# A change to a kernel

A Trainium2 kernel in Tile. Each change is traced through the code before it is run; then its result is given, and at the end why.

## The inputs

From the reference program:

~~~python
D_MODEL = 1024
BATCH = 1
SEQ = 256
DEPTH = 1
HEAD_DIM = 64
NSA_HEADS = 8
NSA_KV_GROUPS = 2
NSA_REP = NSA_HEADS // NSA_KV_GROUPS
CMP_BLOCK = 32
CMP_STRIDE = 16
CMP_HIDDEN = 128
SLC_BLOCK = 64
SLC_TOP = 16
NSA_WINDOW = 512
NSA_QBLOCK = 64
FORCE_SCORE = 1.0e4
DIL_CONFIGS = ((128, 1), (512, 4), (2048, 16))
DIL_GROUPS = 3
DIL_HEADS_PER_GROUP = 4
DIL_HEADS = DIL_GROUPS * DIL_HEADS_PER_GROUP
DIL_QBLOCK = 128
D_FF = 2816
CONV_WIDTH = 3
RMS_EPS = 1e-6
NEG_INF = -1e30
D_IN = (NSA_HEADS * HEAD_DIM + 6 * NSA_KV_GROUPS * HEAD_DIM + 3 * NSA_HEADS
        + 3 * DIL_HEADS * HEAD_DIM + 2 * D_MODEL)
kernel_name = "hybrid_nsa_dilated_gated_merge"
_drawn_inputs = setup_inputs
def setup_inputs(seed: int = 0) -> dict:
    key = jax.random.key(seed)
    ks = jax.random.split(key, 20)
    f = jnp.float32
    dh = HEAD_DIM
    def nrm(k, shape, scale):
        return jax.random.normal(k, shape, f) * scale
    return {
        "x": jax.random.normal(ks[0], (BATCH, SEQ, D_MODEL), f),
        "g_mix": 1.0 + nrm(ks[1], (DEPTH, D_MODEL), 0.01),
        "w_in": nrm(ks[2], (DEPTH, D_MODEL, D_IN), D_MODEL ** -0.5),
        "pe_cmp_k": nrm(ks[3], (DEPTH, CMP_BLOCK, dh), 0.1),
        "w_cmp_k1": nrm(ks[4], (DEPTH, CMP_BLOCK * dh, CMP_HIDDEN), (CMP_BLOCK * dh) ** -0.5),
        "w_cmp_k2": nrm(ks[5], (DEPTH, CMP_HIDDEN, dh), CMP_HIDDEN ** -0.5),
        "pe_cmp_v": nrm(ks[6], (DEPTH, CMP_BLOCK, dh), 0.1),
        "w_cmp_v1": nrm(ks[7], (DEPTH, CMP_BLOCK * dh, CMP_HIDDEN), (CMP_BLOCK * dh) ** -0.5),
        "w_cmp_v2": nrm(ks[8], (DEPTH, CMP_HIDDEN, dh), CMP_HIDDEN ** -0.5),
        "w_proj_nsa": nrm(ks[9], (DEPTH, NSA_HEADS * dh, D_MODEL), (NSA_HEADS * dh) ** -0.5),
        "w_proj_dil": nrm(ks[10], (DEPTH, DIL_HEADS_PER_GROUP * dh, D_MODEL), (DIL_HEADS_PER_GROUP * dh) ** -0.5),
        "w_out": nrm(ks[11], (DEPTH, D_MODEL, D_MODEL), D_MODEL ** -0.5),
        "g_ffn": 1.0 + nrm(ks[12], (DEPTH, D_MODEL), 0.01),
        "w_up": nrm(ks[13], (DEPTH, D_MODEL, 2 * D_FF), D_MODEL ** -0.5),
        "conv_w": nrm(ks[14], (DEPTH, CONV_WIDTH, D_FF), CONV_WIDTH ** -0.5),
        "conv_b": nrm(ks[15], (DEPTH, D_FF), 0.01),
        "w_down": nrm(ks[16], (DEPTH, D_FF, D_MODEL), D_FF ** -0.5),
        "g_final": 1.0 + nrm(ks[17], (D_MODEL,), 0.01),
    }
def setup_inputs(seed=0):
    import zlib
    import numpy as np
    out = dict(_drawn_inputs(seed))
    spreads = {}
    factors = {'g_mix': 8.0,
     'pe_cmp_k': 8.0,
     'pe_cmp_v': 9.743,
     'g_ffn': 30.866,
     'conv_b': 41.613,
     'g_final': 33.064}
    for name, (base, spread) in spreads.items():
        noise = np.random.default_rng([zlib.crc32(name.encode()), seed]).standard_normal(out[name].shape)
        drawn = base * np.exp(spread * noise) if base else spread * noise
        out[name] = __import__('jax').numpy.asarray(drawn.astype(out[name].dtype))
    for name, factor in factors.items():
        out[name] = (out[name] * factor).astype(out[name].dtype)
    return out
~~~

## The kernel

This version passes the check below. Parts that the changes do not touch are left out, as marked.

~~~python
from contextlib import ExitStack
import numpy as np
import concourse.bass as bass
import concourse.bacc as bacc
import concourse.masks as masks
import concourse.tile as tile
from concourse import mybir
from concourse.bass_utils import run_bass_kernel_spmd
F32 = mybir.dt.float32
F32R = mybir.dt.float32r
I32 = mybir.dt.int32
AF = mybir.ActivationFunctionType
OP = mybir.AluOpType
PSUM = bass.MemoryType.PSUM
S = 256
D = 1024
# ... lines 17 to 21 left out
BIG = 1e30
UW = 2240
SLOPE_A = [float(s) for s in (2.0 ** (-8.0 * np.arange(1, 9) / 8)).astype(np.float32)]
SLOPE_B = [float(s) for s in (2.0 ** (-8.0 * np.arange(1, 13) / 12)).astype(np.float32)]
INS = ["x", "g_mix", "w_in", "pe_cmp_k", "w_cmp_k1", "w_cmp_k2", "pe_cmp_v", "w_cmp_v1", "w_cmp_v2",
       "w_proj_nsa", "w_proj_dil", "w_out", "g_ffn", "w_up", "conv_w", "conv_b", "w_down", "g_final"]
def blocks(w):
    def kc(m, *rng):
        m = m.reshape(m.shape[0] // 128, 128, m.shape[1]).transpose(1, 0, 2)
# ... lines 31 to 41 stand in the diff
            b += [kc(wu, (c, c + 256)) for c in (j * 256, DFF + j * 256)]
        if j >= LAG:
            b.append(kc(wd[(j - LAG) * 256:(j - LAG + 1) * 256], (0, D)))
    return [m.reshape(128, -1) for m in b]
def small(w):
    def t(v):
        return v.reshape(-1, 128).T
    return np.concatenate([t(w["g_mix"]), t(w["g_ffn"]), t(w["conv_b"]), t(w["conv_w"]), t(w["pe_cmp_k"]),
                           t(w["pe_cmp_v"]), w["w_cmp_k2"][0], w["w_cmp_v2"][0]], axis=1)
class Unit:
    def __init__(self, n, mm, evac=None, split=None, pre=None):
        self.n, self.mm, self.evac, self.split, self.pre = n, mm, evac, split, pre
        self.raw = self.hi = self.lo = None
def build(ctx, tc, a, out):
    nc = tc.nc
    V, A, P, T = nc.vector, nc.scalar, nc.gpsimd, nc.tensor
    const = ctx.enter_context(tc.tile_pool(name="const", bufs=1))
    wraw = ctx.enter_context(tc.tile_pool(name="wraw", bufs=3))
    wsp = ctx.enter_context(tc.tile_pool(name="wsp", bufs=3))
    ps = ctx.enter_context(tc.tile_pool(name="ps", bufs=2, space=PSUM))
    ctx.enter_context(tc.manual_schedule())
    def pd(shape, tag="d"):
        return ps.tile([128] + shape, F32, name="ps_" + tag, tag=tag, bufs=1 if tag == "s" else 2)
    xT = const.tile([128, 8, S], F32, name="xT")
# ... lines 66 to 73 left out
    units = []
# ... lines 75 to 89 left out
    def parts(groups, w_stationary=True, start=True, stop=True):
        banks = set()
        for (bank, po, ks) in groups:
            for (wh, wl, xh, xl) in ks:
                for x in (xh, xl):
                    l, r = (wh, x) if w_stationary else (x, wh)
                    T.matmul(po, l, r, start=start and bank not in banks, stop=False, skip_group_check=True)
                    banks.add(bank)
        for (bank, po, ks) in groups:
            for n, (wh, wl, xh, xl) in enumerate(ks):
                l, r = (wl, xh) if w_stationary else (xh, wl)
                T.matmul(po, l, r, start=False, stop=stop and n == len(ks) - 1, skip_group_check=True)
    def w3(u, k):
        n = u.n // k
        return (u.hi[:, :u.n].rearrange("p (k c) -> p k c", k=k),
                u.lo[:, :u.n].rearrange("p (k c) -> p k c", k=k))
# ... lines 106 to 115 left out
    def mean_sq(acc, tag):
        p = pd([2], tag)
        for t in range(2):
            T.matmul(p[:, t:t + 1], acc[:, t * 128:(t + 1) * 128], inv_d, start=True, stop=True)
        return p
    def rstd_of(p, name):
        rs = const.tile([128, 2], F32, name=name)
        V.tensor_scalar(rs, p, EPS, None, op0=OP.add)
        P.tensor_tensor(out=rs, in0=rs, in1=nhalf, op=OP.pow)
        return rs
# ... lines 126 to 136 left out
    att = st.enter_context(tc.tile_pool(name="att", bufs=1))
    qa = att.tile([128, 4, S], F32, name="qa")
    Vn = att.tile([128, 2, 280], F32, name="Vn")
    qb = att.tile([128, 6, S], F32, name="qb")
    kb = att.tile([128, 6, S], F32, name="kb")
    vb = att.tile([128, 2, 3, 256], F32, name="vb")
    QS = att.tile([128, 8, S], F32R, name="QS")
    KH = att.tile([128, 2, 2, S], F32R, name="KH")
    KL = att.tile([128, 2, S], F32R, name="KL")
    XC = att.tile([128, 4, 520], F32R, name="XC", tag="MB")
    gates = att.tile([128, 2, 24], F32, name="gates")
    oah = att.tile([128, 4, S], F32R, name="oah")
    oal = att.tile([128, 4, S], F32R, name="oal")
    obh = att.tile([128, 2, S], F32R, name="obh")
    obl = att.tile([128, 2, S], F32R, name="obl")
    rt = {}
    def mmT(u, tiles, k, xh, xl, tag="d"):
        p = pd([len(tiles), S], tag)
        wh, wl = w3(u, k)
        parts([(0, p[:, i], [(wh[:, kt, c * 128:c * 128 + 128], wl[:, kt, c * 128:c * 128 + 128], xh[:, kt], xl[:, kt])
                             for kt in range(k)]) for i, c in enumerate(tiles)])
# ... lines 158 to 165 stand in the diff
            for n in chunks:
                for q, (l, r) in enumerate(((wh, hTh), (wl, hTh), (wh, hTl))):
                    for i in range(2):
                        for kt in range(k0, k0 + n):
                            T.matmul(u.p[:, i], l[:, kt, i * 128:i * 128 + 128], r[:, kt],
# ... lines 171 to 176 stand in the diff
        if 2 * n <= 512:
# ... lines 178 to 187 stand in the diff
    xr = {}
    def ev_cmp(u):
        R = rt["R"]
        t = att.tile([128, 2, 2, 128], F32, name="E", tag="E", bufs=2)
        f = att.tile([128, 4, 256], F32, name="PT", tag="PT", bufs=2)
        for i in range(2):
            p = u.p[:, i].rearrange("p (s two) -> p two s", two=2)
            Rv = R.rearrange("p (s two) -> p two s", two=2)
            for g in range(2):
                for par in range(2):
                    V.tensor_tensor(out=t[par * 64:par * 64 + 64, i, g, :], in0=p[g * 64:g * 64 + 64, par],
                                    in1=Rv[g * 64:g * 64 + 64, par], op=OP.mult)
            for hf in range(2):
                P.tensor_tensor(out=f[:, 2 * i + hf].rearrange("p (c m) -> p c m", m=8),
                                in0=t[:, i].rearrange("p g (c m) -> p (g c) m", m=8),
                                in1=peT[:, None, i * 16 + hf * 8:i * 16 + hf * 8 + 8].to_broadcast([128, 32, 8]),
                                op=OP.add)
        xr["f"] = f
    def split_cmp(i):
        f = xr["f"][:, 2 * i:2 * i + 2]
        hi, lo = XC[:, 2 * i:2 * i + 2, 0:256], XC[:, 2 * i:2 * i + 2, 256:512]
        A.activation(hi, f, AF.Copy)
        V.tensor_sub(lo, f, XC.bitcast(F32)[:, 2 * i:2 * i + 2, 0:256])
    units.append(Unit(2048, mm_chunks((2, 2, 2, 2)), ev_cmp))
    def ev_k(dst, lo, n=2, scale=None):
        def f(u):
            if scale is None:
                V.tensor_tensor(out=dst[:, lo:lo + n], in0=u.p, in1=bc(rt["R"], n), op=OP.mult)
# ... lines 216 to 221 stand in the diff
        for g in range(2):
            h = slice(g * 64, g * 64 + 64)
            o = slice(64 - g * 64, 128 - g * 64)
# ... lines 225 to 231 stand in the diff
            r = u.raw[:, i * 1024:i * 1024 + 1024].rearrange("p (m c) -> p m c", m=8)
            A.activation(d[:, :, 0], r, AF.Copy)
            V.tensor_sub(d[:, :, 1], r, dst.bitcast(F32)[:, :2048].rearrange("p (m h c) -> p m h c", m=8, h=2)[:, :, 0])
# ... lines 235 to 241 stand in the diff
                o = (m // 8) * 8 + m % 8
                x = XC[:, 2 * i + m // 8, o:o + 505:8]
                T.matmul(p[0:64, i].rearrange("p h c -> p (h c)"), x, w[:, m % 8], start=m == 0, stop=m == 15,
                         skip_group_check=True)
        return f
    def ev_v(u):
        for t in range(2):
            A.activation(Vn[:, t, :], u.p[t], AF.Copy, scale=rt["rs"][:, t:t + 1])
        A.activation(gates, Vn[:, :, 256:280], AF.Exp, scale=-1.0)
# ... lines 251 to 258 stand in the diff
            for g in range(2):
                h = slice(g * 64, g * 64 + 64)
                o = slice(64 - g * 64, 128 - g * 64)
                q = slice(g * 4 + 2 * i, g * 4 + 2 * i + 2)
# ... lines 263 to 270 stand in the diff
        units.append(Unit(2048, mm_plain, ev_k(kb, 2 * i)))
    def ev_vb(i):
        def f(u):
            for t in range(2):
                A.activation(vb[:, t, i, :], u.p[t], AF.Copy, scale=rt["rs"][:, t:t + 1])
        return f
    for i in range(3):
        units.append(Unit(2048, lambda u: mm_nat(u, 256), ev_vb(i)))
    ML = {}
    def ev_ml(i):
        def f(u):
            ab = i // 4
            if i % 4 == 0:
                ML[ab] = att.tile([128, 8, S], F32, name="ML%d" % ab, tag="MA" if ab == 0 else "MB")
            ev_k(ML[ab], 2 * (i % 4))(u)
# ... lines 286 to 324 stand in the diff
            V.tensor_tensor(out=x, in0=x, in1=u.p, op=OP.add)
            for k in range(2):
                split_x(2 * c + k, G2)
            if c == 0:
                rt["sqs"] = att.tile([128, 4, 2, S], F32, name="sqs", tag="MA")
            sq = rt["sqs"][:, c]
            P.tensor_tensor(out=sq, in0=x, in1=x, op=OP.mult)
            if c:
                P.tensor_tensor(out=sq, in0=sq, in1=rt["sq"], op=OP.add)
            rt["sq"] = sq
            if c == 3:
                rt["acc2"] = const.tile([128, S], F32, name="acc2")
                P.tensor_tensor(out=rt["acc2"], in0=sq[:, 0], in1=sq[:, 1], op=OP.add)
        return f
    for c in range(4):
        units.append(Unit(2048, mm_out, ev_out(c)))
    ffn = {}
    def ev_u(j):
        def f(u):
            f_ = ffn["pool"]
            U = f_.tile([128, 2, S + 2], F32, name="U", tag="U", bufs=2)
            V.memset(U[:, :, 0:2], 0.0)
            V.tensor_tensor(out=U[:, :, 2:], in0=u.p, in1=bc(rt["R2"], 2), op=OP.mult)
            C = f_.tile([128, 2, S], F32, name="C", tag="C", bufs=2)
            for c in range(2):
                t = 2 * j + c
                A.activation(C[:, c], U[:, c, 2:], AF.Identity, scale=CW(2, t), bias=CB[:, t:t + 1])
            for w in (1, 0):
                for c in range(2):
                    t = 2 * j + c
                    V.scalar_tensor_tensor(C[:, c], U[:, c, w:w + S], CW(w, t), C[:, c], op0=OP.mult, op1=OP.add)
            ffn["C", j] = C
        return f
    def pre_g(j):
        def f(u):
            C = ffn["C", j]
            A.activation(C, C, AF.Gelu_apprx_tanh)
            V.tensor_tensor(out=C, in0=C, in1=bc(rt["R2"], 2), op=OP.mult)
        return f
    def ev_g(j):
        def f(u):
            f_ = ffn["pool"]
            M = f_.tile([128, 2, S], F32, name="M", tag="M", bufs=2)
            V.tensor_tensor(out=M, in0=u.p, in1=ffn["C", j], op=OP.mult)
            ffn["M", j] = M
        return f
    def post_g(j):
        def f():
            f_ = ffn["pool"]
            M = ffn["M", j]
            h = f_.tile([128, 2, S], F32R, name="ah", tag="ah", bufs=4)
            l = f_.tile([128, 2, S], F32R, name="al", tag="al", bufs=4)
            A.activation(h, M, AF.Copy)
            V.tensor_sub(l, M, h.bitcast(F32))
            ffn["a", j] = (h, l)
        return f
    def mm_down_part(u, j, tcs):
        wh, wl = w3(u, 2)
# ... lines 383 to 388 left out
        def f(u):
            if j == 0:
                s2 = pd([2, 512], "s")
                ta = pd([512], "t")
                tb = pd([512], "t")
                ffn["y"] = [[s2[:, 0], s2[:, 1]], [ta, tb]]
            if j < NF - 2:
                mm_down_part(u, j, [(t, ch) for t in range(2) for ch in range(2)])
        return f
    def mm_up(j, o):
        def f(u):
            if j == 0 and o == 0:
                mm_chunks((6, 2))(u)
            else:
                u.p = mmT(u, [0, 1], 8, hTh, hTl, "do"[j % 2])
        return f
    NFIRST = len(units)
    downs = [Unit(2048, mm_down(j)) for j in range(NF)]
    for j in range(NF + LAG):
        if j < NF:
            units.append(Unit(2048, mm_up(j, 0), ev_u(j)))
            units.append(Unit(2048, mm_up(j, 1), ev_g(j), pre=pre_g(j)))
        if j >= LAG:
            units.append(downs[j - LAG])
    off = 0
    for u in units:
# ... lines 415 to 428 stand in the diff
        for j in range(4):
            for g in range(2):
                P.tensor_scalar(TC[:, :, j, g, :], cb, SLOPE_A[g * 4 + j], None, op0=OP.mult)
        for t in range(2):
            P.affine_select(out=TC[:, t].rearrange("p j g c -> p (j g) c"), in_=TC[:, t].rearrange("p j g c -> p (j g) c"),
                            pattern=[[0, 8], [-16, 16]], compare_op=OP.is_ge, fill=BIG, base=128 * t - 31,
                            channel_multiplier=1)
# ... lines 436 to 463 stand in the diff
        p = rt["ph"][0:64]
        A.activation(S2, p[:, :, 0], AF.Copy)
# ... lines 466 to 472 stand in the diff
    def cmp_gelu():
        hk = att.tile([128, 32], F32, name="hk")
        hv = att.tile([128, 4, 32], F32, name="hv")
        p = cmp_["ph"]
        A.activation(hk, p[:, 0], AF.Gelu_apprx_tanh)
# ... lines 478 to 484 stand in the diff
        cmp_["pkv"] = p
    def cmp_kv_ev():
        p = cmp_["pkv"]
        kc = cmp_["kc"]
        for g in range(2):
            V.tensor_copy(kc[g * 64:g * 64 + 64, g * 16:g * 16 + 16], p[g * 64:g * 64 + 64, g * 16:g * 16 + 16])
        vc = att.tile([128, 2, 64], F32, name="vc")
        for g in range(2):
            V.tensor_scalar(vc[:, g, :], p[:, 64:128], tabs["mg"][:, g:g + 1], None, op0=OP.mult)
        cmp_["vc"] = vc
    def make_mg():
        pi = att.tile([128, 1], I32, name="mgi")
        P.iota(pi, pattern=[[0, 1]], base=0, channel_multiplier=1)
        pj = att.tile([128, 1], I32, name="mgj")
        V.tensor_scalar(pj, pi, 16, None, op0=OP.bitwise_and)
        mg = att.tile([128, 2], F32, name="mg")
        V.tensor_scalar(mg[:, 0:1], pj, 0.0, None, op0=OP.is_equal)
        V.tensor_scalar(mg[:, 1:2], pj, 0.0, None, op0=OP.is_gt)
# ... lines 503 to 509 stand in the diff
            self.p = p
        def sm(self):
            E = att.tile([128, 2, 8, 16], F32, name="Ec", tag="c1")
            st_ = att.tile([128, 3, 2, 8], F32, name="cst")
            mn, dn, f = st_[:, 0], st_[:, 1], st_[:, 2]
            V.tensor_tensor(out=E, in0=self.p.rearrange("p t j (g c) -> p t (j g) c", g=2),
                            in1=tabs["TC"].rearrange("p t j g c -> p t (j g) c"), op=OP.add)
            V.tensor_reduce(out=mn, in_=E, op=OP.min, axis=mybir.AxisListType.X)
            V.tensor_tensor(out=E, in0=E, in1=mn[:, :, :, None].to_broadcast([128, 2, 8, 16]), op=OP.subtract)
            A.activation(E, E, AF.Exp, scale=-1.0)
            for t in range(2):
                V.tensor_tensor(out=E[:, t], in0=E[:, t], in1=tabs["M01"][:, t, None, :].to_broadcast([128, 8, 16]),
                                op=OP.mult)
            V.tensor_reduce(out=dn, in_=E, op=OP.add, axis=mybir.AxisListType.X)
            V.tensor_scalar(dn, dn, 1e-30, None, op0=OP.max)
            V.reciprocal(dn, dn)
            for t in range(2):
                V.tensor_tensor(out=f[:, t].rearrange("p (j g) -> p j g", g=2),
                                in0=dn[:, t].rearrange("p (j g) -> p j g", g=2),
                                in1=gates[:, t].rearrange("p (g j b) -> p j g b", g=2, j=4)[:, :, :, 0], op=OP.mult)
            V.tensor_tensor(out=E, in0=E, in1=f[:, :, :, None].to_broadcast([128, 2, 8, 16]), op=OP.mult)
            self.E = E
        def tr(self):
            p = pd([S], "t")
            for t in range(2):
                T.transpose(p[:, t * 128:(t + 1) * 128], self.E[:, t].rearrange("p h c -> p (h c)"), ident)
            self.pt = p
        def te(self):
            pT = att.tile([128, S], F32, name="pcT")
            V.tensor_copy(pT, self.pt)
            cmp_["pT"] = pT
        def pv(self):
            pass
        def fin(self):
            pass
    oA, oB = {}, {}
    class Nsa:
        def __init__(self, j, t):
            self.j, self.t, self.nk = j, t, 128 * (t + 1)
        def qk(self):
            j, t, nk = self.j, self.t, self.nk
            self.s = pd([2, 512], "s")
            for g in range(2):
                o = self.s[:, g, :2 * nk].rearrange("p (b k) -> p b k", b=2)
                q = QS[:, g * 4 + j, t * 128:(t + 1) * 128]
                h = slice(g * 64, g * 64 + 64)
                T.matmul(o, q, KH[:, g, :, :nk], start=True, stop=False)
                T.matmul(o, q[h], KL[h, :, :nk], start=False, stop=True)
        def sm(self):
            j, t, nk = self.j, self.t, self.nk
            E = att.tile([128, 1024], F32, name="E", tag="E", bufs=2)
# ... lines 561 to 566 stand in the diff
                    V.tensor_tensor_reduce(out=self.E[:, i], in0=self.s[:, g, b * nk:(b + 1) * nk],
                                           in1=tabs["TA"][:, g * 4 + j, 256 - nk:256], scale=1.0, scalar=3e38,
                                           op0=OP.add, op1=OP.min, accum_out=mn[:, i:i + 1])
            for i in range(4):
                A.activation(self.E[:, i], self.E[:, i], AF.Exp, bias=mn[:, i:i + 1], scale=-1.0,
                             accum_out=dn[:, i:i + 1])
            V.tensor_scalar(dn, dn, 1e-30, None, op0=OP.max)
            V.reciprocal(dn, dn)
            gt = gates[:, t].rearrange("p (g j b) -> p g j b", g=2, j=4)[:, :, j, 1:3]
            V.tensor_tensor(out=f.rearrange("p (g b) -> p g b", g=2), in0=dn.rearrange("p (g b) -> p g b", g=2),
                            in1=gt, op=OP.mult)
            for i in range(4):
                V.tensor_scalar(self.E[:, i], self.E[:, i], f[:, i:i + 1], None, op0=OP.mult)
        def tr(self):
            n = self.nk // 128
            self.pt = []
            sl = [(g, b, k) for k in range(n) for b in range(2) for g in range(2)]
            for q in range(n):
                p = pd([4, 128], "t")
                for i, (g, b, k) in enumerate(sl[4 * q:4 * q + 4]):
                    T.transpose(p[:, i], self.E[:, 2 * g + b, k * 128:(k + 1) * 128], ident)
                self.pt.append(p)
        def te(self):
            n = self.nk // 128
            self.PT = att.tile([128, 8, 128], F32, name="PT", tag="PT", bufs=2)
            for q in range(n):
                if q == 0:
                    A.activation(self.PT[:, 0:4], self.pt[0], AF.Copy)
                else:
                    V.tensor_copy(self.PT[:, 4:8], self.pt[1])
        def pv(self):
# ... lines 598 to 606 stand in the diff
                for b in range(2):
# ... lines 608 to 620 stand in the diff
        def qk(self):
            s, t, nk = self.s, self.t, self.nk
            pf = pd([2, 512], "s")
            self.ps = pf.rearrange("p b c -> p (b c)")[:, :3 * nk].rearrange("p (g k) -> p g k", g=3)
            h = slice((s % 2) * 64, (s % 2) * 64 + 64)
            for g in range(3):
                T.matmul(self.ps[:, g], qb[h, 2 * g + s // 2, t * 128:(t + 1) * 128],
                         kb[h, 2 * g + s // 2, :nk], start=True, stop=True)
        def sm(self):
            s, t, nk = self.s, self.t, self.nk
            E = att.tile([128, 1024], F32, name="E", tag="E", bufs=2)
# ... lines 632 to 638 stand in the diff
            V.reciprocal(dn, dn)
            V.tensor_scalar(self.E, self.E, dn, None, op0=OP.mult)
        def tr(self):
            n = self.nk // 128
            self.sl = [(g, k) for k in range(n) for g in range(3)]
            self.pt = []
            for i in range(0, len(self.sl), 4):
                p = pd([4, 128], "t")
                for q, (g, k) in enumerate(self.sl[i:i + 4]):
                    T.transpose(p[:, q], self.E[:, g, k * 128:(k + 1) * 128], ident)
                self.pt.append(p)
        def te(self):
            self.PT = att.tile([128, 8, 128], F32, name="PT", tag="PT", bufs=2)
            n = len(self.sl)
            A.activation(self.PT[:, 0:min(4, n)], self.pt[0][:, :min(4, n)], AF.Copy)
            if n > 4:
                V.tensor_copy(self.PT[:, 4:n], self.pt[1][:, :n - 4])
# ... lines 656 to 672 left out
    def load_to(n):
        nonlocal loaded
        while loaded < min(n, len(units)):
            load_unit(units[loaded])
# ... lines 677 to 681 left out
    for c in range(4):
        nc.sync.dma_start(xT[:, 2 * c:2 * c + 2], a["xT"][:, 2 * c:2 * c + 2])
        load_range(u0, c * 512, c * 512 + 512)
    for c in range(2):
        load_range(u1, c * 1024, c * 1024 + 1024)
    kc0 = att.tile([128, 32], F32, name="kc0")
    V.memset(kc0, 0.0)
    cmp_["kc"] = kc0
    for i in range(4):
        V.memset(XC.bitcast(F32)[:, i, 512:520], 0.0)
# ... lines 692 to 697 stand in the diff
        for kt in (2 * c, 2 * c + 1):
# ... lines 699 to 712 stand in the diff
    for i, u in enumerate(units):
        load_to(i + LA)
        for it in at(i - 3):
            it.fin()
        for it in at(i - 2):
# ... lines 718 to 733 stand in the diff
            st.close()
            ffn["pool"] = ctx.enter_context(tc.tile_pool(name="ffn", bufs=1))
            gf = ffn["pool"].tile([128, D], F32, name="gf")
            nc.scalar.dma_start(gf, bass.AP(tensor=a["g_final"].tensor, offset=a["g_final"].offset,
                                            ap=[[0, 128], [1, D]]))
            X = ffn["pool"].tile([128, 2, D], F32, name="X")
            sq = ffn["pool"].tile([128, 512], F32, name="sq")
# ... lines 741 to 754 stand in the diff
        if i == NFIRST + 1:
            rt["R2"] = rows_of(rt["rs2"], "R2", "o")
            units[NFIRST].evac(units[NFIRST])
        if post:
            post.pop()()
        if u.pre:
            u.pre(u)
        if u.evac and i not in (0, NFIRST):
            u.evac(u)
        if i >= NFIRST and u.pre:
            post.append(post_g(len([q for q in units[:i] if q.pre])))
        for it in at(i - 2):
            it.pv()
        for it in at(i - 1):
# ... lines 769 to 778 stand in the diff
            p = pd([512], "o")
            for c in range(4):
                T.transpose(p[:, c * 128:c * 128 + 128], xT[:, 4 * h + c, t * 128:(t + 1) * 128], ident)
            A.activation(X[:, t, h * 512:(h + 1) * 512], p, AF.Copy)
    ss3 = const.tile([128, 4], F32, name="ss3")
    rs3 = const.tile([128, 2], F32, name="rs3")
    for t in range(2):
        for ch in range(2):
# ... lines 787 to 789 left out
            V.tensor_tensor(out=xs, in0=xs, in1=ffn["y"][t][ch], op=OP.add)
            A.activation(sq, xs, AF.Square, scale=1.0 / 32, accum_out=ss3[:, 2 * t + ch:2 * t + ch + 1])
            V.tensor_tensor(out=xs, in0=xs, in1=gf[:, ch * 512:(ch + 1) * 512], op=OP.mult)
            r = rs3[:, t:t + 1]
            if ch == 0:
                P.tensor_tensor(out=r, in0=ss3[:, 2 * t:2 * t + 1], in1=epsc, op=OP.add)
        P.tensor_tensor(out=r, in0=r, in1=ss3[:, 2 * t + 1:2 * t + 2], op=OP.add)
        P.tensor_tensor(out=r, in0=r, in1=nhalf[:, 0:1], op=OP.pow)
# ... lines 798 to 820 left out
~~~

## The check

Each version is built for the chip and then run in the instruction-level simulator with its race detector on. The run must end, and the outputs must be finite and agree with the reference within bounds. A version can fail by a data race, a semaphore race, a deadlock, NaN or inf, wrong values, a read of memory that it has not written, or a refusal by the build. The simulator fills memory that was never written with NaN and refuses most reads of bytes that still belong to an earlier tile. Tile gives a tile its slot at its first write; tiles of one tag take their slots in the order in which the code first writes them, while other ready work may be reordered; a deadlock over slots is found when the kernel is built.

## Change 1, to the kernel above

~~~diff
--- before.py
+++ after.py
@@ -31,11 +31,12 @@
         return np.concatenate([m[:, :, c0:c1] for c0, c1 in rng], axis=2)
     wi, wu, wd = w["w_in"][0], w["w_up"][0], w["w_down"][0]
     b = [kc(wi, (512, 768)), kc(wi, (768, 896), (1024, 1152)), kc(wi, (896, 1024), (1152, 1304)),
-         kc(w["w_cmp_k1"][0], (0, 128)), kc(w["w_cmp_v1"][0], (0, 128))]
-    b += [kc(wi, *[(h * 64, h * 64 + 64) for h in (2 * i, 2 * i + 4, 2 * i + 1, 2 * i + 5)]) for i in range(2)]
+         None, kc(w["w_cmp_k1"][0], (0, 128)), kc(w["w_cmp_v1"][0], (0, 128)), None]
+    for i in range(2):
+        b[3 + 3 * i] = kc(wi, *[(h * 64, h * 64 + 64) for h in (2 * i, 2 * i + 4, 2 * i + 1, 2 * i + 5)])
     b += [kc(wi, (c, c + 256)) for c in range(1304, DIN, 256)]
     pn = w["w_proj_nsa"][0].reshape(2, 4, 64, D).transpose(1, 0, 2, 3).reshape(512, D)
-    b += [kc(pn, (0, 512)), kc(pn, (512, 1024)), kc(w["w_proj_dil"][0], (0, D))]
+    b += [kc(w["w_proj_dil"][0], (0, D)), kc(pn, (0, 512)), kc(pn, (512, 1024))]
     b += [kc(w["w_out"][0], (c, c + 256)) for c in range(0, D, 256)]
     for j in range(NF + LAG):
         if j < NF:
@@ -158,8 +159,9 @@
         return p
     def mm_plain(u):
         u.p = mmT(u, [0, 1], 8, hTh, hTl)
-    def mm_chunks(chunks):
-        def f(u):
+    def mm_chunks(chunks, hooks=()):
+        def f(u):
+            hk = dict(hooks)
             u.p = pd([2, S])
             wh, wl = w3(u, 8)
             k0 = 0
@@ -171,6 +173,8 @@
                                      start=kt == 0 and i == 0 and q == 0, stop=kt == 7 and q == 2,
                                      skip_group_check=True)
                 k0 += n
+                if k0 in hk:
+                    hk[k0]()
         return f
     def mm_nat(u, n):
         wh, wl = w3(u, 8)
@@ -178,10 +182,8 @@
             p = pd([2, n])
             u.p = [p[:, 0], p[:, 1]]
         else:
-            u.p = []
-            for t in range(2):
-                pt = pd([n])
-                u.p.append(pt)
+            p = pd([2, 512], "s")
+            u.p = [p[:, 0, :n], p[:, 1, :n]]
         parts([(t if 2 * n > 512 else 0, u.p[t],
                 [(wh[:, kt], wl[:, kt], hTh[:, kt, t * 128:t * 128 + 128], hTl[:, kt, t * 128:t * 128 + 128])
                  for kt in range(8)]) for t in range(2)], False)
@@ -216,6 +218,9 @@
             else:
                 V.scalar_tensor_tensor(dst[:, lo:lo + n], u.p, scale, bc(rt["R"], n), op0=OP.mult, op1=OP.mult)
         return f
+    def norm1():
+        p = mean_sq(rt["acc1"], "o")
+        rt["rs"] = rstd_of(p, "rs")
     def ev_ka(u):
         k = att.tile([128, 2, S], F32, name="E", tag="E", bufs=2)
         V.tensor_tensor(out=k, in0=u.p, in1=bc(rt["R"], 2), op=OP.mult)
@@ -225,7 +230,7 @@
             A.activation(KH[h, g], k[h], AF.Copy)
             V.tensor_sub(KL[h], k[h], KH.bitcast(F32)[h, g])
             A.activation(KH[o, g], k[h], AF.Copy)
-    units.append(Unit(2048, mm_chunks((2, 2, 2, 2)), ev_ka))
+    units.append(Unit(2048, mm_chunks((2, 2, 2, 2), [(4, norm1)]), ev_ka))
     def split_w1(u, c0, c1):
         for i, dst in enumerate((u.hi, u.lo)):
             d = dst[:, :2048].rearrange("p (m h c) -> p m h c", m=8, h=2)
@@ -235,7 +240,7 @@
     def mm_w1(i):
         def f(u):
             if i == 0:
-                rt["ph"] = pd([2, 2, 128], "o")
+                rt["ph"] = pd([2, 2, 128])
             p = rt["ph"]
             for m in range(16):
                 w = (u.hi, u.lo)[m // 8][:, :2048].rearrange("p (m c) -> p m c", m=8)
@@ -251,8 +256,6 @@
         V.tensor_scalar(gates, gates, 1.0, None, op0=OP.add)
         V.reciprocal(gates, gates)
     units.append(Unit(2240, lambda u: mm_nat(u, 280), ev_v))
-    units.append(Unit(2048, mm_w1(0), split=split_w1))
-    units.append(Unit(2048, mm_w1(1), split=split_w1))
     def ev_qa(i):
         def f(u):
             ev_k(qa, 2 * i, scale=-0.125)(u)
@@ -263,8 +266,10 @@
                 A.activation(QS[h, q], qa[h, 2 * i:2 * i + 2], AF.Copy)
                 V.tensor_sub(QS[o, q], qa[h, 2 * i:2 * i + 2], QS.bitcast(F32)[h, q])
         return f
-    for i in range(2):
-        units.append(Unit(2048, mm_plain, ev_qa(i)))
+    units.append(Unit(2048, mm_plain, ev_qa(0)))
+    units.append(Unit(2048, mm_w1(0), split=split_w1))
+    units.append(Unit(2048, mm_w1(1), split=split_w1))
+    units.append(Unit(2048, mm_plain, ev_qa(1)))
     for i in range(3):
         units.append(Unit(2048, mm_plain, ev_k(qb, 2 * i, scale=-0.125)))
     for i in range(3):
@@ -286,39 +291,38 @@
         return f
     for i in range(8):
         units.append(Unit(2048, mm_plain, ev_ml(i)))
+    mixh, mixl = [], []
+    def mm_pd(u):
+        for h in range(4):
+            p = mmT(u, [2 * h, 2 * h + 1], 2, obh, obl, "do"[h % 2])
+            mB = ML[1][:, 2 * h:2 * h + 2]
+            V.tensor_tensor(out=mB, in0=p, in1=mB, op=OP.mult)
+    units.append(Unit(2048, mm_pd))
     def mm_pn(i):
         def f(u):
+            mh = att.tile([128, 4, S], F32R, name="mixh", tag="E", bufs=2)
+            ml = att.tile([128, 4, S], F32R, name="mixl", tag="PT", bufs=2)
+            mixh.append(mh)
+            mixl.append(ml)
             for h in range(2):
                 p = mmT(u, [2 * h, 2 * h + 1], 4, oah, oal)
-                m = ML[0][:, 4 * i + 2 * h:4 * i + 2 * h + 2]
+                hs = slice(4 * i + 2 * h, 4 * i + 2 * h + 2)
+                ho = slice(2 * h, 2 * h + 2)
+                m = ML[0][:, hs]
                 V.tensor_tensor(out=m, in0=p, in1=m, op=OP.mult)
+                V.tensor_tensor(out=m, in0=m, in1=ML[1][:, hs], op=OP.add)
+                A.activation(mh[:, ho], m, AF.Copy)
+                V.tensor_sub(ml[:, ho], m, mh.bitcast(F32)[:, ho])
         return f
     for i in range(2):
         units.append(Unit(2048, mm_pn(i)))
-    mixh, mixl = [], []
-    def mm_pd(u):
-        wh, wl = w3(u, 2)
-        for h in range(4):
-            if h % 2 == 0:
-                mh = att.tile([128, 4, S], F32R, name="mixh", tag="E", bufs=2)
-                ml = att.tile([128, 4, S], F32R, name="mixl", tag="PT", bufs=2)
-                mixh.append(mh)
-                mixl.append(ml)
-            p = mmT(u, [2 * h, 2 * h + 1], 2, obh, obl, "do"[h % 2])
-            hs = slice(2 * h, 2 * h + 2)
-            mB = ML[1][:, hs]
-            V.tensor_tensor(out=mB, in0=p, in1=mB, op=OP.mult)
-            P.tensor_tensor(out=mB, in0=mB, in1=ML[0][:, hs], op=OP.add)
-            ho = slice(2 * (h % 2), 2 * (h % 2) + 2)
-            A.activation(mh[:, ho], mB, AF.Copy)
-            V.tensor_sub(ml[:, ho], mB, mh.bitcast(F32)[:, ho])
-    units.append(Unit(2048, mm_pd))
     def mm_out(u):
         u.p = pd([2, S])
         wh, wl = w3(u, 8)
-        parts([(0, u.p[:, i], [(wh[:, kt, i * 128:i * 128 + 128], wl[:, kt, i * 128:i * 128 + 128],
-                                mixh[kt // 4][:, kt % 4], mixl[kt // 4][:, kt % 4]) for kt in range(8)])
-               for i in range(2)])
+        for k in range(4):
+            parts([(0, u.p[:, i], [(wh[:, kt, i * 128:i * 128 + 128], wl[:, kt, i * 128:i * 128 + 128],
+                                    mixh[kt // 4][:, kt % 4], mixl[kt // 4][:, kt % 4])
+                                   for kt in (2 * k, 2 * k + 1)]) for i in range(2)], start=k == 0, stop=k == 3)
     def ev_out(c):
         def f(u):
             x = xT[:, 2 * c:2 * c + 2]
@@ -415,14 +419,22 @@
         u.off = off
         off += 128 * u.n
     tabs = {}
+    base = att.tile([128, 256], F32, name="base")
+    pen = att.tile([128, 4, 256], F32, name="pen")
     def make_tables():
+        P.iota(base, pattern=[[-1, 256]], base=128, channel_multiplier=1, allow_small_or_imprecise_dtypes=True)
+        P.memset(pen, 0.0)
         E_ = att.tile([128, 1024], F32, name="E", tag="E", bufs=2)
-        scr = att.tile([128, 8, 128], F32, name="PT", tag="PT", bufs=2)
-        scr = scr.rearrange("p a b -> p (a b)")
-        base = scr[:, 0:256]
-        P.iota(base, pattern=[[-1, 256]], base=128, channel_multiplier=1, allow_small_or_imprecise_dtypes=True)
-        bi = scr.bitcast(I32)[:, 256:512]
+        bi = E_.bitcast(I32)[:, 0:256]
         P.iota(bi, pattern=[[-1, 256]], base=256, channel_multiplier=1)
+        pi = E_.bitcast(I32)[:, 256:768].rearrange("p (a b) -> p a b", a=2)
+        for i, r in enumerate((4, 16)):
+            V.tensor_scalar(pi[:, i], bi, r - 1, None, op0=OP.bitwise_and)
+            V.tensor_scalar(pen[:, 2 + i], pi[:, i], 0.0, BIG, op0=OP.is_gt, op1=OP.mult)
+        P.affine_select(out=pen, in_=pen, pattern=[[0, 4], [-1, 256]], compare_op=OP.is_ge, fill=BIG,
+                        base=128, channel_multiplier=1)
+        P.affine_select(out=pen[:, 1], in_=pen[:, 1], pattern=[[1, 256]], compare_op=OP.is_ge, fill=BIG,
+                        base=0, channel_multiplier=-1)
         cb = att.tile([128, 2, 16], F32, name="cb")
         P.iota(cb, pattern=[[128, 2], [-16, 16]], base=-31, channel_multiplier=1, allow_small_or_imprecise_dtypes=True)
         TC = att.tile([128, 2, 4, 2, 16], F32, name="TC")
@@ -436,28 +448,9 @@
         M01 = att.tile([128, 2, 16], F32, name="M01")
         V.tensor_scalar(M01, cb, 0.0, None, op0=OP.is_ge)
         TA = att.tile([128, 8, 256], F32, name="TA", tag="MA")
-        for h in (0, 4, 1, 5, 2, 6, 3, 7):
-            P.tensor_scalar(TA[:, h], base, SLOPE_A[h], None, op0=OP.mult)
-            P.affine_select(out=TA[:, h], in_=TA[:, h], pattern=[[-1, 256]], compare_op=OP.is_ge, fill=BIG,
-                            base=128, channel_multiplier=1)
-        pen = scr[:, 512:1024].rearrange("p (a b) -> p a b", a=2)
-        pi = E_.bitcast(I32)[:, 0:512].rearrange("p (a b) -> p a b", a=2)
-        for i, r in enumerate((4, 16)):
-            V.tensor_scalar(pi[:, i], bi, r - 1, None, op0=OP.bitwise_and)
-            V.tensor_scalar(pen[:, i], pi[:, i], 0.0, BIG, op0=OP.is_gt, op1=OP.mult)
-        TB = att.tile([128, 4, 3, 256], F32, name="TB")
-        for s in range(4):
-            for g in range(3):
-                t = TB[:, s, g]
-                P.tensor_scalar(t, base, SLOPE_B[g * 4 + s], None, op0=OP.mult)
-                P.affine_select(out=t, in_=t, pattern=[[-1, 256]], compare_op=OP.is_ge, fill=BIG,
-                                base=128, channel_multiplier=1)
-                if g == 0:
-                    P.affine_select(out=t, in_=t, pattern=[[1, 256]], compare_op=OP.is_ge, fill=BIG,
-                                    base=0, channel_multiplier=-1)
-                else:
-                    P.tensor_tensor(out=t, in0=t, in1=pen[:, g - 1], op=OP.add)
-        tabs.update(TC=TC, M01=M01, TA=TA, TB=TB)
+        tabs.update(TC=TC, M01=M01, TA=TA)
+    def table(out, slope, kind):
+        V.scalar_tensor_tensor(out, base, slope, pen[:, kind], op0=OP.mult, op1=OP.add)
     cmp_ = {}
     def cmp_sum():
         S2 = att.tile([64, 2, 128], F32, name="S2", tag="c1")
@@ -466,7 +459,8 @@
         V.tensor_tensor(out=S2, in0=p[:, :, 1], in1=S2, op=OP.add)
         cmp_["S2"] = S2
     def cmp_fold():
-        p = pd([2, 32], "o")
+        cmp_["cm"] = pd([512], "o")
+        p = cmp_["cm"][:, 0:64].rearrange("p (i c) -> p i c", i=2)
         for i in range(2):
             T.matmul(p[:, i], cmp_["S2"][:, i], tabs["E2"], start=True, stop=True)
         cmp_["ph"] = p
@@ -478,7 +472,7 @@
         A.activation(hv, p[:, 1, None, :].to_broadcast([128, 4, 32]), AF.Gelu_apprx_tanh)
         cmp_["hk"], cmp_["hv"] = hk, hv
     def cmp_kv():
-        p = pd([160], "o")
+        p = cmp_["cm"][:, 64:224]
         for g in range(2):
             T.matmul(p[g * 64:g * 64 + 64, 0:32], w2[:, 0, :], cmp_["hk"], start=True, stop=True)
         T.matmul(p[:, 64:128], cmp_["hv"].rearrange("p r c -> p (r c)"), w2[:, 1, :], start=True, stop=True)
@@ -503,7 +497,7 @@
         tabs["mg"] = mg
     class Cmp:
         def qk(self):
-            p = pd([2, 4, 32], "t")
+            p = cmp_["cm"][:, 256:512].rearrange("p (t j c) -> p t j c", t=2, j=4)
             for t in range(2):
                 for j in range(4):
                     T.matmul(p[:, t, j], qa[:, j, t * 128:(t + 1) * 128], cmp_["kc"], start=True, stop=True)
@@ -561,6 +555,9 @@
             self.E = E[:, :4 * nk].rearrange("p (a k) -> p a k", a=4)
             st_ = att.tile([128, 12], F32, name="ast", tag="ast", bufs=2)
             mn, dn, f = st_[:, 0:4], st_[:, 4:8], st_[:, 8:12]
+            if t == 1:
+                for g in range(2):
+                    table(tabs["TA"][:, g * 4 + j], SLOPE_A[g * 4 + j], 0)
             for g in range(2):
                 for b in range(2):
                     i = 2 * g + b
@@ -598,9 +595,6 @@
             j, t = self.j, self.t
             if t == 1:
                 oA[j] = pd([S], "o")
-                T.matmul(oA[j], cmp_["vc"][j * 32:j * 32 + 32].rearrange("p g d -> p (g d)"),
-                         cmp_["pT"][j * 32:j * 32 + 32, :], start=True, stop=False, skip_group_check=True,
-                         tile_position=(j * 32, 0))
             n = self.nk // 128
             i = 0
             for k in range(n):
@@ -608,13 +602,20 @@
                     for g in range(2):
                         T.matmul(oA[j][g * 64:g * 64 + 64, t * 128:(t + 1) * 128],
                                  Vn[:, k, b * 128 + g * 64:b * 128 + g * 64 + 64], self.PT[:, i],
-                                 start=False, stop=t == 0 and k == n - 1 and b == 1, skip_group_check=True)
+                                 start=t == 1 and i < 2, stop=False, skip_group_check=True)
                         i += 1
+            if t == 0 and j:
+                cmp_pv(j)
         def fin(self):
-            j = self.j
-            if self.t == 0:
-                A.activation(oah[:, j], oA[j], AF.Copy)
-                V.tensor_sub(oal[:, j], oA[j], oah.bitcast(F32)[:, j])
+            if self.t == 0 and self.j:
+                nsa_out(self.j)
+    def cmp_pv(j):
+        T.matmul(oA[j], cmp_["vc"][j * 32:j * 32 + 32].rearrange("p g d -> p (g d)"),
+                 cmp_["pT"][j * 32:j * 32 + 32, :], start=False, stop=True, skip_group_check=True,
+                 tile_position=(j * 32, 0))
+    def nsa_out(j):
+        A.activation(oah[:, j], oA[j], AF.Copy)
+        V.tensor_sub(oal[:, j], oA[j], oah.bitcast(F32)[:, j])
     class Dil:
         def __init__(self, s, t):
             self.s, self.t, self.nk = s, t, 128 * (t + 1)
@@ -632,7 +633,11 @@
             self.E = E[:, :3 * nk].rearrange("p (g k) -> p g k", g=3)
             st_ = att.tile([128, 12], F32, name="ast", tag="ast", bufs=2)
             mn, dn = st_[:, 0:1], st_[:, 4:5]
-            V.tensor_tensor_reduce(out=self.E, in0=self.ps, in1=tabs["TB"][:, s, :, 256 - nk:256], scale=1.0,
+            if t == 1:
+                tabs["TB"] = att.tile([128, 3, 256], F32, name="TB", tag="TB", bufs=2)
+                for g in range(3):
+                    table(tabs["TB"][:, g], SLOPE_B[g * 4 + s], g + 1)
+            V.tensor_tensor_reduce(out=self.E, in0=self.ps, in1=tabs["TB"][:, :, 256 - nk:256], scale=1.0,
                                    scalar=3e38, op0=OP.add, op1=OP.min, accum_out=mn)
             A.activation(self.E, self.E, AF.Exp, bias=mn, scale=-1.0, accum_out=dn)
             V.tensor_scalar(dn, dn, 1e-30, None, op0=OP.max)
@@ -692,6 +697,12 @@
     E2 = att.tile([64, 32], F32, name="E2")
     V.tensor_tensor(out=E2, in0=ident[0:64, 0:32], in1=ident[0:64, 32:64], op=OP.add)
     tabs["E2"] = E2
+    A.activation(kc0, kc0, AF.Copy)
+    wm = att.tile([128, 512], F32, name="PT", tag="PT", bufs=2)
+    V.memset(wm, 0.0)
+    pw = pd([512], "t")
+    for n in (512, 512, 256):
+        T.matmul(pw[:, :n], wm[:, :128], wm[:, :n], start=True, stop=True)
     load_to(3)
     sq1 = att.tile([128, 8, S], F32, name="sq1", tag="MA")
     for c in range(4):
@@ -699,14 +710,17 @@
             split_x(kt, G1)
         split_range(u0, c * 512, c * 512 + 512)
     for c in range(4):
-        A.activation(sq1[:, 2 * c:2 * c + 2], xT[:, 2 * c:2 * c + 2], AF.Square)
+        q = sq1[:, 2 * c:2 * c + 2]
+        P.tensor_tensor(out=q, in0=xT[:, 2 * c:2 * c + 2], in1=xT[:, 2 * c:2 * c + 2], op=OP.mult)
+        if c:
+            P.tensor_tensor(out=q, in0=q, in1=sq1[:, 2 * c - 2:2 * c], op=OP.add)
         split_range(u1, c * 512, c * 512 + 512)
-    for n in (4, 2, 1):
-        P.tensor_tensor(out=sq1[:, 0:n], in0=sq1[:, 0:n], in1=sq1[:, n:2 * n], op=OP.add)
-    items = {7: [Cmp()]}
+    rt["acc1"] = sq1[:, 0]
+    P.tensor_tensor(out=rt["acc1"], in0=sq1[:, 6], in1=sq1[:, 7], op=OP.add)
+    items = {8: [Cmp()]}
     seq = [Nsa(j, t) for j in range(4) for t in (1, 0)] + [Dil(s, t) for s in range(4) for t in (1, 0)]
     for n, it in enumerate(seq):
-        items.setdefault(7 + n, []).append(it)
+        items.setdefault(5 + n, []).append(it)
     def at(i):
         return items.get(i, [])
     post = []
@@ -718,16 +732,15 @@
             it.te()
         for it in at(i - 1):
             it.sm()
-        if i == 2:
-            split_cmp(0)
-            split_cmp(1)
-        if i == 5:
+        if i == 6:
             cmp_sum()
-        if i == 6:
+        if i == 7:
             cmp_gelu()
-        if i == 7:
+        if i == 8:
             cmp_kv_ev()
-        if i == 24:
+        if i == 11:
+            nsa_out(0)
+        if i == 23:
             for m in range(2):
                 A.activation(ML[m], ML[m], AF.Sigmoid)
         if i == NFIRST:
@@ -741,14 +754,13 @@
         u.mm(u)
         if 2 <= i + 2 < len(units):
             split_unit(units[i + 2])
-        if i == 0:
-            p = mean_sq(sq1[:, 0], "o")
-            rt["rs"] = rstd_of(p, "rs")
-            make_mg()
-            make_tables()
         if i == 1:
             rt["R"] = rows_of(rt["rs"], "R", "o")
             u0.evac(u0)
+            split_cmp(0)
+            split_cmp(1)
+            make_mg()
+            make_tables()
         if i == NFIRST:
             p = mean_sq(rt["acc2"], "o")
             rt["rs2"] = rstd_of(p, "rs2")
@@ -769,10 +781,12 @@
             it.tr()
         for it in at(i):
             it.qk()
-        if i == 5:
+        if i == 6:
             cmp_fold()
-        if i == 6:
+        if i == 7:
             cmp_kv()
+        if i == 10:
+            cmp_pv(0)
         if NFIRST + 4 <= i < NFIRST + 8:
             q = i - NFIRST - 4
             t, h = q // 2, q % 2
~~~

### Trace

1. Inventory, in diff order.
- `blocks`: weight order changes; two `None` places are filled at `b[3 + 3 * i]`; the dilated projection precedes `pn`.
- `mm_chunks`: `hooks` run at a value of `k0`; `norm1` uses PSUM tag "o".
- `mm_nat`: the wide case takes one "s" tile.
- `mm_w1`: `ph` goes from tag "o" to "d".
- Unit order: qa(0), w1(0), w1(1), qa(1).
- `mm_pd` precedes `mm_pn`; the mix tiles (tags E, PT) move into `mm_pn`; `mm_out` is cut into four `parts`.
- `make_tables`: `base` and `pen` become own tiles; TA and TB are built late by `table`; TB has tag "TB", two slots.
- `cmp_fold`, `cmp_kv`, `Cmp.qk`: share one "o" bank, `cm`.
- `Nsa.pv`/`fin`: `cmp_pv` and `nsa_out` split off.
- Start: warm-up matmuls, squares and their sum on GpSimd.
- Main loop: items start at 5, Cmp at 8; hook indices move, Sigmoid from 24 to 23.

2. Unit numbers and blocks. Units are 0 cmp, 1 ka, 2 v, 3 qa(0), 4 and 5 w1, 6 qa(1), 7-9 qb, 10-12 kb, 13-15 vb, 16-23 ml, 24 pd, 25-26 pn, 27-30 out, so NFIRST is 31. The list b holds seven entries first, `None` at 3 and 6, filled for i = 0 and 1. D_IN is 512+768+24+2304+2048 = 5656, and (5656-1304)/256 = 17, which is 3+3+3+8. The blocks line up with the units.

3. Is `rs` ready for `rows_of`? `norm1` runs inside unit 1's mm after k0 = 4. `rows_of(rt["rs"], "R", "o")` comes after `u.mm(u)` in trip 1. `acc1` is the running pair sum: q at c=3 holds all four pairs in `sq1[:, 6:8]`, and 6 plus 7 is the whole sum. It is set before the loop. This order is sound.

4. Do the PSUM tags run out? Banks are d 2, t 2, o 2, s 2, eight in all. `ph` takes d at i=4; unit 5 takes no d bank; unit 6 needs the slot of unit 3, already evacuated. `cmp_sum` reads `ph` at i=6 before `u.mm`. For "o": `cm` is first written at i=6, and `oA[0]` at i=7 (item 5, pv two trips later). `oA[1]` (item 7) is written at i=9 in pv and follows `cm`; Cmp is item 8, so its `sm` reads `cm` earlier in trip 9. `oA[2]` (item 9) is written at i=11, after `nsa_out(0)` in the same trip. No cycle appears.

5. Is the `cm` sharing harmful through the zero region? Each matmul there carries `start=True, stop=True`; the Trainium skill's PSUM page says `first_mm` clears bits and not data. `cmp_fold` takes columns 0:64, `cmp_kv` 64:224 and `Cmp.qk` 256:512, with no accumulation chain across them. The values survive.

6. The oA start flags: at t=1, `start=t == 1 and i < 2`, so i=0 and i=1 are g=0 and g=1, which lie on partitions 0-63 and 64-127. They clear different quadrants. For t=0, columns 0:128 have clear bits, so the first write there overwrites and the next adds. `cmp_pv(0)` runs at the end of i=10; `Cmp.te` writes `pT` at the start of i=10, and `vc` comes from i=8. Accumulation and operands are in order.

7. Space and tables. TB was 4*3*256*4 = 12288 bytes per partition; now it is 2*3072 = 6144, plus `base` 1024 and `pen` 4096, 11264 together, so this shrinks. TA is first written in `Nsa.sm` at t=1 for rows g*4+j, and the t=0 item reads the same rows afterwards. TB for one s is made at t=1 and held in `tabs` for t=0. `pen` rows match groups: 0 causal, 1 causal and window, 2 and 3 residues 4 and 16. `scalar_tensor_tensor` has all operands in SBUF at partition 0. Legal and written before use.

8. QS for item 5: unit 3's `ev_qa(0)` writes heads j = 0 and 1 of both groups; items 5 to 8 use j = 0 and 1. Items from 9 need j = 2, written at i=6. Dil starts at 13, when qb and kb (7-12) exist; its pv comes at 15, after unit 15's evac. Fine.

9. Does Sigmoid at i == 23 see a whole ML? The line is `A.activation(ML[m], ML[m], AF.Sigmoid)` for m = 0 and 1, over all `[128, 8, S]`. In the loop body it stands before `if i == NFIRST:` and so before `u.mm(u)`. The evac, `if u.evac and i not in (0, NFIRST): u.evac(u)`, stands after `u.mm(u)`. ML[1] is created at `ev_ml(4)`, unit 20, and filled by `ev_k(ML[ab], 2 * (i % 4))`: unit 20 writes 0:2, unit 21 writes 2:4, unit 22 writes 4:6, unit 23 writes 6:8. At the hook in trip 23 only trips up to 22 have evacuated. So ML[1][:, 6:8] is unwritten when Sigmoid reads it. ML[0] (units 16-19) is complete.

10. Might the trip number be off by one? Before the change the hook was at 24, when unit 23 was the last ml unit; that position also has the ml units at 16-23, since the move of qa and w1 keeps the count. No printed line evacuates unit 23 earlier; the `u0.evac(u0)` exception covers only unit 0. Nothing closes the question.

11. What does the read meet? ML[1] has tag "MB", shared with `XC`, [128, 4, 520] at 4 bytes, 8320 bytes per partition. ML[1][:, 6:8] is bytes 6144 to 8192, which XC filled. ML[1] owns the slot since its first write at unit 20, yet those bytes were last written for XC. The simulator refuses such a read. Were it let through, unit 23 would overwrite with raw values and the last two gate tiles would lack the sigmoid.

12. The rest: `mm_pd` at unit 24 multiplies ML[1] before `mm_pn` adds it, and `mixh` and `mixl` take tags E and PT after the last Dil item (20, fin at 23). `mm_out` starts only at k=0 and stops at k=3. No further fault shows.

13. Forecast: the Sigmoid at trip 23 reads the last quarter of ML[1] ahead of its only write, on every schedule, as the dependence follows program order. The build has no evident reason to refuse it, so the first failure should be the simulator refusing a read of bytes still belonging to `XC`. Wrong values would be the consequence only if that read were let through.

Verdict before the run: it reads memory that it has not written, or goes out of bounds (chance of passing: 3 in 100).

### Result

The version read memory that it had not written, or went out of bounds.

~~~text
RuntimeError: Attempt to read data for sbuf tensor ML1_1927 (id: 172) accessed memory that's potentially conflicting with
  - XC_93 (line 147, 
~~~

## Trying a fix

Steps 9 and 11 found this fault: `ML1_1927` (id 172) is `ML[1]`, read by the trip-23 Sigmoid, and `XC_93` owned the bytes earlier. Line 147 stands in the cut `XC_93` entry. Only `ML[1]` must wait for trip 24; `ML[0]` can stay at 23.

~~~diff
--- before.py
+++ after.py
@@ -741,7 +741,6 @@
         if i == 11:
             nsa_out(0)
-        if i == 23:
-            for m in range(2):
-                A.activation(ML[m], ML[m], AF.Sigmoid)
+        if i in (23, 24):
+            A.activation(ML[i - 23], ML[i - 23], AF.Sigmoid)
         if i == NFIRST:
             st.close()
~~~

Unit 23's evac now precedes the Sigmoid of `ML[1]`, which still precedes `mm_pd` in trip 24; `ML[0]` is complete after unit 19 and first used in unit 25. No tile or PSUM bank is added. The remaining risk is a second fault in the reordered projections or `mm_out`, but their tags, operands and start flags agree with the printed code, so a pass is likely. Chance of passing: 90 in 100.

The patched version passed the check.

The pass confirms that the printed order was at fault and that no second fault stops the check; a chip was not tried. The patch cures that order and gives up only the earlier trip for that tile, while `ML[0]` stays at 23. Moving the whole loop back to `if i == 24:` would also give the right order, but would undo that line.

## Why change 1 failed

The rule is the checker's: most reads of bytes that still belong to an earlier tile are refused, and this one is. Before the change, the hook at 24 protected the same statement, since it came after the evac of unit 23 and before the first use of the gates.

By the code, a chip would be harmed too (not run): unit 23 would later write values without the sigmoid over `ML[1][:, 6:8]`, and `mm_pd` would multiply gates without the sigmoid.

The trace in hindsight. The forecast before the first run was right. Step 9 decided it by placing the hook before the evac of unit 23, and step 11 named the pair of tiles that the message prints, which settles what the early read meets. The patched version keeps the reordered units, the shared `cm` bank, the late tables and the moved start flags and passes the check.

To carry over. When a hook tied to a loop index is moved earlier, check whether it stands before or after that trip's evacuation, and list which units have written each slice that it reads by then.
